# Issue-order hints on ScalarE, PE warm-up matmuls, and a new place for expert 0's routing work

A Trainium2 kernel in Tile, reviewed for correctness before it was run.

## The reference

~~~python
import jax, jax.numpy as jnp
from jax import lax
import numpy as np
D_MODEL = 1024
BATCH = 1
SEQ = 512
DEPTH = 1
D_MIX = D_MODEL
N_HEADS = 8
N_KV_HEADS = 2
HEAD_DIM = 64
D_ATTN = N_HEADS * HEAD_DIM
D_KV = N_KV_HEADS * HEAD_DIM
WINDOW = 128
BLOCK = 128
D_GMLP = D_MIX - D_ATTN
CHUNK = 128
N_GMLP_GROUPS = 8
GMLP_GROUP_DIM = D_GMLP // N_GMLP_GROUPS
D_IN = D_ATTN + 2 * D_KV + 2 * D_GMLP
N_EXPERTS = 16
CAPACITY_FACTOR = 2
D_FF_EXPERT = 2816
EPS = 1e-6
MASK_VALUE = -1e30
kernel_name = "hymba_ec_hybrid_encoder_block"
def rms_norm(x, g):
    xf = x.astype(jnp.float32)
    y = xf * lax.rsqrt(jnp.mean(xf * xf, axis=-1, keepdims=True) + EPS)
    return (y * g.astype(jnp.float32)).astype(x.dtype)
def layer_norm(x, g, b):
    xf = x.astype(jnp.float32)
    mu = jnp.mean(xf, axis=-1, keepdims=True)
    xc = xf - mu
    y = xc * lax.rsqrt(jnp.mean(xc * xc, axis=-1, keepdims=True) + EPS)
    return (y * g.astype(jnp.float32) + b.astype(jnp.float32)).astype(x.dtype)
def modulate(h, shift, scale):
    return h * (1 + scale[:, None, :]) + shift[:, None, :]
def alibi_slopes(n):
    return jnp.exp2(-8.0 * jnp.arange(1, n + 1, dtype=jnp.float32) / n)
def windowed_gqa(q, k, v, sink):
    b, s = q.shape[:2]
    nb = s // BLOCK
    g = N_HEADS // N_KV_HEADS
    qb = q.reshape(b, nb, BLOCK, N_KV_HEADS, g, HEAD_DIM)
    def band(t):
        tp = jnp.pad(t, ((0, 0), (BLOCK, BLOCK), (0, 0), (0, 0)))
        tp = tp.reshape(b, nb + 2, BLOCK, N_KV_HEADS, HEAD_DIM)
        return jnp.concatenate([tp[:, :-2], tp[:, 1:-1], tp[:, 2:]], axis=2)
    kb, vb = band(k), band(v)
    scores = jnp.einsum('bnqkgd,bnskd->bnkgqs', qb, kb).astype(jnp.float32) * (HEAD_DIM ** -0.5)
    blk = jnp.arange(nb)[:, None] * BLOCK
    q_pos = blk + jnp.arange(BLOCK)[None, :]
    k_pos = blk - BLOCK + jnp.arange(3 * BLOCK)[None, :]
    dist = jnp.abs(q_pos[:, :, None] - k_pos[:, None, :])
    valid = (dist <= WINDOW) & (k_pos[:, None, :] >= 0) & (k_pos[:, None, :] < s)
    slopes = alibi_slopes(N_HEADS).reshape(N_KV_HEADS, g)
    scores = scores - slopes[:, :, None, None] * dist[None, :, None, None].astype(jnp.float32)
    scores = jnp.where(valid[None, :, None, None], scores, MASK_VALUE)
    sink_l = sink.astype(jnp.float32).reshape(N_KV_HEADS, g)[:, :, None]
    m = jnp.maximum(scores.max(axis=-1), sink_l)
    p = jnp.exp(scores - m[..., None])
    denom = p.sum(axis=-1) + jnp.exp(sink_l - m)
    probs = (p / denom[..., None]).astype(v.dtype)
    out = jnp.einsum('bnkgqs,bnskd->bnqkgd', probs, vb)
    return out.reshape(b, s, D_ATTN)
def spatial_gating(u, v, ln_g, ln_b, w_s, b_s):
    b, s = v.shape[:2]
    nb = s // CHUNK
    vn = layer_norm(v, ln_g, ln_b).reshape(b, nb, CHUNK, N_GMLP_GROUPS, GMLP_GROUP_DIM)
    z = jnp.einsum('gts,bnsgc->bntgc', w_s, vn) + b_s.T[:, :, None]
    return u * z.reshape(b, s, D_GMLP)
def expert_choice_ffn(h, w_router, w_gate, w_up, w_down):
    b, s, d = h.shape
    cap = CAPACITY_FACTOR * s // N_EXPERTS
    aff = jax.nn.softmax((h @ w_router).astype(jnp.float32), axis=-1)
    gates, idx = lax.top_k(jnp.swapaxes(aff, 1, 2), cap)
    xs = jax.vmap(lambda hb, ib: hb[ib])(h, idx)
    hid = jax.nn.silu(jnp.einsum('becd,edf->becf', xs, w_gate)) * jnp.einsum('becd,edf->becf', xs, w_up)
    out = jnp.einsum('becf,efd->becd', hid, w_down) * gates[..., None].astype(h.dtype)
    return jax.vmap(lambda ob, ib: jnp.zeros((s, d), h.dtype).at[ib.reshape(-1)].add(ob.reshape(-1, d)))(out, idx)
def setup_inputs(seed: int = 0) -> dict:
    key = jax.random.key(seed)
    ks = jax.random.split(key, 24)
    nrm = jax.random.normal
    L, D = DEPTH, D_MODEL
    return {
        "x": nrm(ks[0], (BATCH, SEQ, D), jnp.float32),
        "c": nrm(ks[1], (BATCH, D), jnp.float32),
        "w_ada": nrm(ks[2], (L, D, 6 * D), jnp.float32) * (0.5 * D ** -0.5),
        "b_ada": 0.01 * nrm(ks[3], (L, 6 * D), jnp.float32),
        "norm_pre_mix": 1.0 + 0.1 * nrm(ks[4], (L, D), jnp.float32),
        "norm_post_mix": 1.0 + 0.1 * nrm(ks[5], (L, D), jnp.float32),
        "w_in": nrm(ks[6], (L, D, D_IN), jnp.float32) * D ** -0.5,
        "sink": 0.5 * nrm(ks[7], (L, N_HEADS), jnp.float32),
        "sgu_ln_g": 1.0 + 0.1 * nrm(ks[8], (L, D_GMLP), jnp.float32),
        "sgu_ln_b": 0.01 * nrm(ks[9], (L, D_GMLP), jnp.float32),
        "w_s": nrm(ks[10], (L, N_GMLP_GROUPS, CHUNK, CHUNK), jnp.float32) * CHUNK ** -0.5,
        "b_s": 1.0 + 0.1 * nrm(ks[11], (L, N_GMLP_GROUPS, CHUNK), jnp.float32),
        "norm_out_attn": 1.0 + 0.1 * nrm(ks[12], (L, D_ATTN), jnp.float32),
        "norm_out_gmlp": 1.0 + 0.1 * nrm(ks[13], (L, D_GMLP), jnp.float32),
        "w_out": nrm(ks[14], (L, D_MIX, D), jnp.float32) * D_MIX ** -0.5,
        "norm_pre_ffn": 1.0 + 0.1 * nrm(ks[15], (L, D), jnp.float32),
        "norm_post_ffn": 1.0 + 0.1 * nrm(ks[16], (L, D), jnp.float32),
        "w_router": nrm(ks[17], (L, D, N_EXPERTS), jnp.float32) * D ** -0.5,
        "w_gate": nrm(ks[18], (L, N_EXPERTS, D, D_FF_EXPERT), jnp.float32) * D ** -0.5,
        "w_up": nrm(ks[19], (L, N_EXPERTS, D, D_FF_EXPERT), jnp.float32) * D ** -0.5,
        "w_down": nrm(ks[20], (L, N_EXPERTS, D_FF_EXPERT, D), jnp.float32) * D_FF_EXPERT ** -0.5,
    }
def reference(x, c, w_ada, b_ada, norm_pre_mix, norm_post_mix, w_in, sink, sgu_ln_g, sgu_ln_b,
              w_s, b_s, norm_out_attn, norm_out_gmlp, w_out, norm_pre_ffn, norm_post_ffn,
              w_router, w_gate, w_up, w_down):
    b, s, _ = x.shape
    for l in range(DEPTH):
        mod = jax.nn.silu(c) @ w_ada[l] + b_ada[l]
        shift1, scale1, gate1, shift2, scale2, gate2 = jnp.split(mod, 6, axis=-1)
        h = modulate(rms_norm(x, norm_pre_mix[l]), shift1, scale1)
        proj = h @ w_in[l]
        q, k, v, zg = jnp.split(proj, [D_ATTN, D_ATTN + D_KV, D_ATTN + 2 * D_KV], axis=-1)
        attn = windowed_gqa(q.reshape(b, s, N_HEADS, HEAD_DIM),
                            k.reshape(b, s, N_KV_HEADS, HEAD_DIM),
                            v.reshape(b, s, N_KV_HEADS, HEAD_DIM), sink[l])
        u, vg = jnp.split(jax.nn.gelu(zg), 2, axis=-1)
        gm = spatial_gating(u, vg, sgu_ln_g[l], sgu_ln_b[l], w_s[l], b_s[l])
        mix = jnp.concatenate([rms_norm(attn, norm_out_attn[l]), rms_norm(gm, norm_out_gmlp[l])], axis=-1)
        x = x + gate1[:, None, :] * rms_norm(mix @ w_out[l], norm_post_mix[l])
        h2 = modulate(rms_norm(x, norm_pre_ffn[l]), shift2, scale2)
        y = expert_choice_ffn(h2, w_router[l], w_gate[l], w_up[l], w_down[l])
        x = x + gate2[:, None, :] * rms_norm(y, norm_post_ffn[l])
    return x
_drawn_inputs = setup_inputs
def setup_inputs(seed=0):
    import zlib
    import numpy as np
    out = dict(_drawn_inputs(seed))
    spreads = {}
    factors = {'sink': 6.305, 'sgu_ln_b': 17.039}
    for name, (base, spread) in spreads.items():
        noise = np.random.default_rng([zlib.crc32(name.encode()), seed]).standard_normal(out[name].shape)
        drawn = base * np.exp(spread * noise) if base else spread * noise
        out[name] = __import__('jax').numpy.asarray(drawn.astype(out[name].dtype))
    for name, factor in factors.items():
        out[name] = (out[name] * factor).astype(out[name].dtype)
    return out
~~~

## The kernel before

This version passed the check below.

Parts that the change does not touch are left out, as marked.

~~~python
from contextlib import ExitStack
import concourse.bass as bass
import concourse.tile as tile
from concourse import mybir
from concourse._compat import with_exitstack
F32 = mybir.dt.float32
F32R = mybir.dt.float32r
BF16 = mybir.dt.bfloat16
I32 = mybir.dt.int32
AF = mybir.ActivationFunctionType
OP = mybir.AluOpType
P = 128
S, D = 512, 1024
NB = S // P
KD = D // P
NH, NKV, HD = 8, 2, 64
DA = NH * HD
DKV = NKV * HD
DG = D - DA
NG = 8
DIN = DA + 2 * DKV + 2 * DG
NE = 16
FF = 2816
FH = FF // 2
CAP = 2 * S // NE
EPS = 1e-6
N1, N2 = 6, 3
RPAD = 248
_SET = dict(dynamic_dma_scratch_size=1024)
NJ = FH // P
LAG = 2
WPL = {0: 1, 1: 5, 2: 3, 3: 0}
ORDER = (0, 0, 0, 1, 2, 3)
SEQ = "d0 m1 q0 d1 m2 d2 m3 q1 d3 m4 q2 d4 m5 q3 d5 m6 q4 d6 m7 a0 q5 d7 a1 q6 a2 q7 a3"
U0 = 2
GS, RS = 20, 20
M3 = (10, 11, 12, 13, 15)
GV = 7
AE = (5, 11, 13)
YC = (10, 12, 14, 17)
HIP = (1, 3, 5, 7)
ZC = (7, 9, 11, 13)
XC = (13, 15, 17, 21)
OWS = (8, 9, 6, 7)
TINY = 2.0 ** -126
ALPHA = (2 / 3) ** 0.2
GUESS = 520466879.0
@with_exitstack
def encoder_block(ctx, tc, x, c, w_ada, b_ada, norm_pre_mix, norm_post_mix, w_in, sink, sgu_ln_g,
# ... lines 50 to 52 left out
    cp = ctx.enter_context(tc.tile_pool(name="cp", bufs=1))
    rs = ctx.enter_context(tc.tile_pool(name="rs", bufs=2))
    ps = ctx.enter_context(tc.tile_pool(name="ps", bufs=8, space=bass.MemoryType.PSUM))
    def phase(name, side, bufs=1):
        st = ExitStack()
        return st, st.enter_context(tc.tile_pool(name=name, bufs=bufs, side=side, reuse_waits="tile"))
# ... lines 59 to 61 left out
    def slot(shape, name="s"):
        return sl.tile([P] + shape, F32, name=name, tag="slot")
    def place(i, shape, dt, name):
        return cp.tile([P] + shape, dt, name=name, tag=f"place{i}")
    def bank(name="b"):
        return ps.tile([P, 512], F32, name=name, tag="bank")
# ... lines 68 to 71 left out
    prm = ea.tile([P, 2, P], F32, name="prm")
    prm2 = ea.tile([12, 2 * P], F32, name="prm2")
# ... lines 74 to 83 left out
    x_sb = cp.tile([P, NB, D], F32, name="x_sb")
# ... lines 85 to 101 left out
    def more_loads():
# ... lines 103 to 110 left out
        nsink = at.tile([P, NH], F32, name="nsink")
        nc.sync.dma_start(nsink, sink.to_broadcast([P, NH]))
        wr = cp.tile([P, KD, NE], F32, name="wr")
# ... lines 114 to 117 left out
        sgu = ea.tile([P, 2 * D], F32, name="sgu")
# ... lines 119 to 126 left out
    ident = cp.tile([P, P], F32, name="ident")
# ... lines 128 to 130 left out
    ones = cp.tile([P, 9], F32, name="ones")[:, 0:1]
    nc.gpsimd.memset(ones, 1.0)
    iota64 = cp.tile([P, CAP], F32, name="iota64")
    nc.gpsimd.iota(iota64, pattern=[[1, CAP]], base=0, channel_multiplier=0,
                   allow_small_or_imprecise_dtypes=True)
    before = cp.tile([P, 3 * P + S], BF16, name="before")
# ... lines 137 to 139 left out
    dist = at.tile([P, 3 * P], BF16, name="dist")
    qs = cp.tile([P, 4], F32, name="qs")
    for h in range(NH):
        nc.gpsimd.memset(qs[h // 4 * 64:h // 4 * 64 + 64, h % 4:h % 4 + 1], -HD ** -0.5 * 2.0 ** (h + 1))
    wsp = cp.tile([P, KD, 32], F32, name="wsp")
    nc.gpsimd.memset(wsp, 0.0)
    fold = cp.tile([P, NE], F32, name="fold")
    def t2k(shape, dt=F32, name="t2"):
        return ea.tile([P] + shape, dt, name=name, tag="t2", bufs=3)
# ... lines 149 to 158 left out
    def rsqrt(dst, h, n):
        i = rs.tile([P, n], I32, name="rs_i", tag=f"rs_i{min(n, 2)}", bufs=2 if n == 1 else 1)
        nc.vector.tensor_scalar(i, h.bitcast(I32), -0.5, GUESS, op0=OP.mult, op1=OP.add)
        y = i.bitcast(F32)
        t = rs.tile([P, n], F32, name="rs_t", tag=f"rs_t{min(n, 2)}", bufs=2 if n == 1 else 1)
        def square():
            if n == 1:
                nc.vector.scalar_tensor_tensor(t, y, h, y, op0=OP.mult, op1=OP.mult)
            else:
                nc.vector.tensor_tensor(t, y, y, op=OP.mult)
                nc.vector.tensor_tensor(t, t, h, op=OP.mult)
        square()
        p = rs.tile([P, n], F32, name="rs_p", tag=f"rs_y{min(n, 2)}")
        nc.vector.scalar_tensor_tensor(p, t, 5 / 3 / ALPHA ** 2, t, op0=OP.add, op1=OP.mult)
        z = rs.tile([P, n], F32, name="rs_y", tag=f"rs_y{min(n, 2)}")
        nc.vector.scalar_tensor_tensor(z, p, 1.25 / ALPHA ** 4, y, op0=OP.add, op1=OP.mult)
        y = z
        square()
        nc.vector.scalar_tensor_tensor(dst, t, 1.5, y, op0=OP.add, op1=OP.mult)
    def sumsq(dst, src, junk):
        nc.scalar.activation(junk, src, AF.Square, accum_out=dst)
    pc = [cp.tile([P, n], F32, name=f"pc{i}") for i, n in enumerate((64, 64))]
    def pcol(nm, k, n=1):
        i, r = col[nm]
        return pc[i][:, r + k:r + k + n]
    def param_cols(i, n):
        p = bank("pp")
        nc.tensor.transpose(p[:, :n], prm[:n, i], ident[:n, :n])
        nc.vector.tensor_copy(pc[i][:, :n], p[:, :n])
    param_cols(0, np0)
    cs = cp.tile([P, 8], F32, name="cs")
    nc.scalar.activation(cs, pcol("c", 0, 8), AF.Exp, scale=-1.0)
    nc.vector.tensor_scalar(cs, cs, 1.0, None, op0=OP.add)
    nc.vector.reciprocal(cs, cs)
    nc.vector.tensor_tensor(cs, cs, pcol("c", 0, 8), op=OP.mult)
    nc.vector.tensor_scalar(pcol("ba", 8, 8), pcol("ba", 8, 8), 1.0, None, op0=OP.add)
    pp = cp.tile([P, 2, 12], F32, name="pp2")
    def pair_cols():
        p = bank("pp")
        for i in range(2):
            nc.tensor.transpose(p[:, i * 12:(i + 1) * 12], prm2[:, i::2], ident[:12, :12])
        nc.vector.tensor_copy(pp, p[:, :24].rearrange("p (i r) -> p i r", i=2))
        nc.vector.tensor_scalar(pp[:, :, 4:8], pp[:, :, 4:8], 1.0, None, op0=OP.add)
    junk = ea.tile([P, D], BF16, name="junk")
    ssx = cp.tile([P, NB], F32, name="ssx")
    rx = cp.tile([P, NB], F32, name="rx")
    xT = [place(i, [4, S], F32, "xT") for i in range(2)]
    rxb = ea.tile([P, S], F32, name="rxb")
    def x_cols(b):
        for i in range(2):
            p = bank()
            for k in range(4):
                kk = i * 4 + k
                nc.tensor.transpose(p[:, k * P:(k + 1) * P], x_sb[:, b, kk * P:(kk + 1) * P], ident)
            o, v = xT[i][:, :, b * P:(b + 1) * P], p.rearrange("p (k t) -> p k t", k=4)
            if b < NB - 1:
                nc.vector.tensor_copy(o, v)
            else:
                nc.scalar.activation(o, v, AF.Copy)
    def x_rsqrt(b0, b1):
        v = ssx[:, b0:b1]
        nc.vector.tensor_scalar(v, v, -0.5 / D, -0.5 * EPS, op0=OP.mult, op1=OP.add)
        rsqrt(rx[:, b0:b1], v, b1 - b0)
    def x_norm():
        p = bank("rxp")
        for b in range(NB):
            nc.tensor.transpose(p[:, b * P:(b + 1) * P], rx[:, b:b + 1].to_broadcast([P, P]), ident)
        nc.scalar.activation(rxb, p, AF.Copy)
    s1 = cp.tile([P, 8], F32, name="s1")
    sh1 = cp.tile([P, 8], F32, name="sh1")
    hhp = [place(i, [2, S], F32R, "hh") for i in "az"] + [place(3, [4, S], F32R, "hh")]
    hlp = [place(4 + i, [4, S], F32R, "hl") for i in range(2)]
    hh = [hhp[k // 2][:, k % 2] if k < 4 else hhp[2][:, k - 4] for k in range(KD)]
    hl = [hlp[k // 4][:, k % 4] for k in range(KD)]
    def mod_rows(pm, col, w, n, first, last):
# ... lines 234 to 243 left out
    def mod1_rows(k):
# ... lines 245 to 250 left out
        rows = rs.tile([P, P], F32, name="rows", bufs=1)
        nc.vector.tensor_copy(rows, pm[:, :P])
        m = mod_cols(rows, P)[:, 0]
        ms = rs.tile([P, 2], F32, name="ms")
        nc.vector.reduce_sum(ms, m.rearrange("p (s r) -> p s r", s=2), axis=mybir.AxisListType.X)
        mod1_end(k, ms[:, 0:1], ms[:, 1:2])
    def mod1_end(k, shift, scale):
        nc.vector.scalar_tensor_tensor(s1[:, k:k + 1], scale, pcol("ba", 8 + k), pcol("npm", k), op0=OP.add, op1=OP.mult)
        nc.vector.tensor_tensor(sh1[:, k:k + 1], shift, pcol("ba", k), op=OP.add)
# ... lines 260 to 264 left out
    def wparts():
        return (ea.tile([P, 640], F32R, name="wh", bufs=3), ea.tile([P, 640], F32R, name="wl", bufs=3))
    def split(hi, lo, src):
        nc.scalar.activation(hi, src, AF.Copy)
        nc.gpsimd.tensor_tensor(lo, src, hi.bitcast(F32), op=OP.subtract)
# ... lines 270 to 285 left out
    G0 = cp.tile([P, D], F32, name="G0")
    mods = cp.tile([P, 4, 8], F32, name="mods")
    g1c, sh2, s2, g2c = (mods[:, i] for i in range(4))
    rb = cp.tile([P, NE], F32, name="rb")
    acc = {}
    def mod2(i, kk):
        t = slot([2, D], name="ada2")
        nc.sync.dma_start(t, ada[:, 2 * kk:2 * kk + 2, 2 + i])
        if kk == 0:
            acc[i] = (ea if i < 2 else at).tile([P, D], F32, name="racc")
        for r in range(2):
            k = 2 * kk + r
            if k == 0:
                nc.vector.tensor_scalar(acc[i], t[:, r], cs[:, k:k + 1], None, op0=OP.mult)
            else:
                nc.vector.scalar_tensor_tensor(acc[i], t[:, r], cs[:, k:k + 1], acc[i], op0=OP.mult, op1=OP.add)
    def mod2_sum(i):
        pm = bank("pm2")
        pairs = i in (1, 2)
        mod_rows(pm, ones, acc[i].rearrange("p (j w q) -> p j q w", j=4, q=2) if pairs else
                 acc[i].rearrange("p (j w) -> p j w", j=4), 256, True, True)
        nc.scalar.activation(acc[i][:, :256], pm[:, :256], AF.Copy)
    def mod2_cols(i):
        if i < 2:
# ... lines 310 to 312 left out
        mv = mods[:, i].rearrange("p (j q) -> p q j", j=4)
        nc.vector.tensor_tensor(mv, m, pp[:, :, 4 * (i - 1):4 * i] if pairs else
                                pcol("ba", 16 + 8 * i, 8).rearrange("p (j q) -> p q j", j=4), op=OP.add)
        if i == 0:
            nc.vector.tensor_tensor(g1c, g1c, pcol("pom", 0, 8), op=OP.mult)
            spread(G0, g1c)
        elif i == 2:
            nc.vector.tensor_tensor(mv, mv, pp[:, :, 8:12], op=OP.mult)
            pb = bank("pb")
            for k in range(KD):
                mod_rows(pb, sh2[:, k:k + 1], wr[:, k:k + 1].to_broadcast([P, 4, NE]), NE, k == 0, k == KD - 1)
            nc.vector.tensor_scalar(rb, pb[:, :NE], -1.0, None, op0=OP.mult)
            nc.vector.scalar_tensor_tensor(wsp[:, :, :NE], wr, -1.0, s2.unsqueeze(2).to_broadcast([P, KD, NE]),
                                           op0=OP.mult, op1=OP.mult)
        elif i == 3:
            nc.vector.tensor_tensor(g2c, g2c, pcol("pof", 0, 8), op=OP.mult)
    def spread(dst, cols):
        for i in range(2):
            p = bank("spr")
            for k in range(4):
                kk = i * 4 + k
                nc.tensor.matmul(p[:, k * P:(k + 1) * P], cols[:, kk:kk + 1].to_broadcast([P, P]), ident,
                                 start=True, stop=True)
            nc.scalar.activation(dst[:, i * 512:(i + 1) * 512], p, AF.Copy)
    for b in range(NB):
        sumsq(ssx[:, b:b + 1], x_sb[:, b], junk)
        if b == NB - 1:
            x_rsqrt(0, NB)
        x_cols(b)
    def emit(what, k):
        if what == "m":
            mod1_rows(k)
        elif what == "d":
            modulate(k)
        elif what == "q":
            if k == KD - 1:
                for i in range(2):
                    p = bank()
                    for g in range(4):
                        nc.tensor.transpose(p[:, g * P:(g + 1) * P], wst[:, i * 4 + g], ident)
                    nc.scalar.activation(wsT[:, i * 4:(i + 1) * 4], p.rearrange("p (g t) -> p g t", g=4), AF.Copy)
            qkv(k)
            if k == 0:
# ... lines 356 to 360 left out
            elif k == 6:
                load_gu("g", 1)
        else:
            mod2(0, k)
    emit("m", 0)
# ... lines 366 to 370 left out
    pair_cols()
    nc.vector.tensor_scalar(nsink, nsink, -1.0, None, op0=OP.mult)
    nc.vector.tensor_tensor(fold, ident[:, 0:16], ident[:, 32:48], op=OP.add)
    for j in (2, 3):
        nc.vector.tensor_tensor(fold, fold, ident[:, 32 * j:32 * j + 16], op=OP.add)
    qk = at.tile([P, 5, S], F32, name="qk")
    qT, kT = qk[:, 0:4], qk[:, 4]
    nc.vector.tensor_copy(kT, qkp[4])
    for m in range(4):
        nc.scalar.activation(qT[:, m], qkp[m], AF.Copy, scale=qs[:, m:m + 1])
    v_sb = at.tile([P, NB, DKV], F32, name="v_sb")
    vT = t2k([S])
# ... lines 383 to 386 left out
    def attn_scores(n, j):
# ... lines 388 to 390 left out
        pr = at.tile([P, 2, 3 * P + 1], F32, name="pr", bufs=LAG + 2)
        nc.gpsimd.tensor_copy(pr[:, :, w], nsink.rearrange("p (g j) -> p j g", j=4)[:, j])
        m = rs.tile([P, 2], F32, name="am", bufs=3)
        dn = rs.tile([P, 2], F32, name="dn", bufs=3)
        for g in range(2):
            h = g * 4 + j
            sp = bank("sp")
            nc.tensor.matmul(sp[:, :w], qT[g * 64:(g + 1) * 64, j, n * P:(n + 1) * P],
                             kT[g * 64:(g + 1) * 64, k0 * P:k1 * P], start=True, stop=True)
            nc.vector.tensor_tensor_reduce(out=pr[:, g, :w], in0=sp[:, :w], in1=dist[:, off:off + w],
                                           scale=2.0 ** -(h + 1), scalar=nsink[:, h:h + 1], op0=OP.add, op1=OP.min,
                                           accum_out=m[:, g:g + 1])
            nc.scalar.activation(pr[:, g, :w + 1], pr[:, g, :w + 1], AF.Exp, bias=m[:, g:g + 1], scale=-1.0,
                                 accum_out=dn[:, g:g + 1])
        nc.vector.reciprocal(dn, dn)
        for g in range(2):
            nc.gpsimd.tensor_scalar(pr[:, g, :w], pr[:, g, :w], dn[:, g:g + 1], 0.0, op0=OP.mult, op1=OP.add)
        probs[n, j] = pr
    pTs = {}
    def attn_out(n, j):
        k0, k1 = max(0, n - 1), min(NB, n + 2)
        nk = k1 - k0
        if j == 0 or (n, j) == (NB - 1, 2):
            po[n, j] = bank("po")
        else:
            po[n, j] = po[n, j - 1]
        for g in range(2):
            if j % 2 == 0:
                pTs[g] = at.tile([P, 3, 2, P], F32, name="pT", tag="pT", bufs=2)
            pt = bank("ptr")
            for i in range(nk):
                nc.tensor.transpose(pt[:, i * P:(i + 1) * P], probs[n, j][:, g, i * P:(i + 1) * P], ident)
            o, v = pTs[g][:, :nk, j % 2], pt[:, :nk * P].rearrange("p (i q) -> p i q", i=nk)
            if g:
                nc.vector.tensor_copy(o, v)
            else:
                nc.scalar.activation(o, v, AF.Copy)
        if j % 2:
            for i in range(nk):
# ... lines 430 to 434 left out
    def mix_parts(b, i):
        if (b, i) not in mix:
            mix[b, i] = place("az"[i], [2, 4 * P], F32R, "mix")
        return mix[b, i][:, 0], mix[b, i][:, 1]
    sqs, pva = {}, {}
    rav = cp.tile([P, 3, NB], F32, name="rav")
    ra, rz, vg = (rav[:, i] for i in range(3))
    def attn_end(n, j0, j1):
        mh, ml = mix_parts(n, 0)
        c, p = slice(j0 * P, j1 * P), po[n, j0]
        nc.scalar.activation(mh[:, c], p[:, c], AF.Copy)
        nc.vector.tensor_tensor(ml[:, c], p[:, c], mh[:, c].bitcast(F32), op=OP.subtract)
        if j0 == 0:
            sqs[n] = at.tile([P, S], F32, name="sq") if n < NB - 1 else place("z", [S], F32, "sq")
        nc.scalar.activation(sqs[n][:, c], p[:, c], AF.Square)
    def attn_var(n):
# ... lines 451 to 454 left out
        v = rs.tile([P, 1], F32, name="vv")
        nc.vector.tensor_scalar(v, p[:, 0:1], -0.5 / DA, -0.5 * EPS, op0=OP.mult, op1=OP.add)
        rsqrt(ra[:, n:n + 1], v, 1)
    def gate_norm():
        mv = rs.tile([P, NB, 2], F32, name="mv", bufs=1)
        for b in range(NB):
            st = rs.tile([P, 6], F32, name="st")
# ... lines 462 to 464 left out
        h = rs.tile([P, NB], F32, name="hv", bufs=1)
        nc.vector.tensor_scalar(h, mv[:, :, 1], EPS, -0.5, op0=OP.add, op1=OP.mult)
        r = rs.tile([P, NB], F32, name="rln", bufs=1)
# ... lines 468 to 471 left out
    def spatial():
        for g in range(0, NG, 2):
# ... lines 474 to 477 left out
            for r in range(2):
                u = us[0][:, :, (g + r) * 64:(g + r + 1) * 64]
                nc.vector.scalar_tensor_tensor(u, pz[:, r * 256:(r + 1) * 256].rearrange("p (b c) -> p b c", b=NB),
                                               pcol("bs", g + r), u, op0=OP.add, op1=OP.mult)
    def gmlp_var():
        for b in range(NB):
            sumsq(vg[:, b:b + 1], us[0][:, b], ow.tile([P, S], BF16, name="jk"))
        nc.vector.tensor_scalar(vg, vg, -0.5 / DG, -0.5 * EPS, op0=OP.mult, op1=OP.add)
        rsqrt(rz, vg, NB)
    def gmlp_cols(b):
        z = us[0][:, b]
        p = bank("mx")
        for k in range(4):
            nc.tensor.transpose(p[:, k * P:(k + 1) * P], z[:, k * P:(k + 1) * P], ident)
        mh, ml = mix_parts(b, 1)
        nc.scalar.activation(mh, p, AF.Copy)
        nc.vector.tensor_tensor(ml, p, mh.bitcast(F32), op=OP.subtract)
    pacc = {}
    def unit(s, k):
        if k == 0:
            pacc[s] = [bank("p" + s) for _ in range(NB)]
        wh, wl = (w[:, :512] for w in wparts())
        split(wh, wl, w_gu[s, k // 4][:, k % 4])
        for b in range(NB):
            t = slice(b * P, (b + 1) * P)
            mm3(pacc[s][b], hh[k][:, t], hl[k][:, t], wh, wl, k == 0, k == KD - 1)
    def v_rows():
        pv = bank("pv")
        for b in range(NB):
            nc.tensor.transpose(pv[:, b * P:(b + 1) * P], vT[:, b * P:(b + 1) * P], ident)
        nc.vector.tensor_copy(v_sb.rearrange("p b d -> p (b d)"), pv)
    def gelu(s, dst):
        for b in range(NB):
            nc.scalar.activation(dst[:, b], pacc[s][b], AF.Gelu_apprx_tanh)
    for k in range(KD):
        unit("g", k)
        if k == 0:
            v_rows()
        mod2(1 + k // 4, k % 4)
        if k == 2:
            mod2_cols(0)
        if k in (0, 3):
            load_gu("u", k // 3)
    gelu("g", vn)
    for k in range(U0):
        unit("u", k)
        if k == 0:
            mod2_cols(1)
            gate_norm()
    wo = {}
    def out_weights(kk):
        t = slot([2, D], name="wo")
        if kk < 2:
            for g in range(2):
                r0 = g * 256 + kk * P
                nc.sync.dma_start(t[g * HD:(g + 1) * HD], w_out[0, r0:r0 + P, :].rearrange("(j d) f -> d j f", d=HD))
        else:
            nc.sync.dma_start(t, rows_of(w_out[0, kk * 256:(kk + 1) * 256, :]))
        for r in range(2):
            k = kk * 2 + r
            g = pcol("noa", k) if k < 4 else pcol("nog", k - 4)
            if k in WPL:
                w = place(WPL[k], [2, D], F32R, "wo")
                pieces = [(w[:, 0], w[:, 1], slice(0, D))]
                wo[k] = [(w[:, 0, c], w[:, 1, c]) for c in (slice(0, S), slice(S, D))]
            elif k < KD - 1:
                w = wz[k - 4]
                pieces = [(w[:, :D], w[:, D:2 * D], slice(0, D))]
                wo[k] = [(w[:, c:c + S], w[:, D + c:D + c + S]) for c in (0, S)]
            else:
                w = [t[:, 2 * D:2 * D + S] for t in wz] + [ow.tile([P, S], F32R, name="wz7")]
                wo[k] = [(w[0], w[1]), (w[2], w[3])]
                pieces = [(w[0], w[1], slice(0, S)), (w[2], w[3], slice(S, D))]
            for hi, lo, c in pieces:
                if k in HIP:
                    nc.gpsimd.tensor_scalar(hi, t[:, r, c], g, 0.0, op0=OP.mult, op1=OP.add)
                else:
                    nc.scalar.activation(hi, t[:, r, c], AF.Copy, scale=g)
                nc.vector.scalar_tensor_tensor(lo, t[:, r, c], g, hi.bitcast(F32), op0=OP.mult, op1=OP.subtract)
    aff = cp.tile([P, NB, NE], F32, name="aff")
    afs = cp.tile([P, NB, NE], F32, name="afs")
    r2 = cp.tile([P, NB], F32, name="r2")
    pyb, ty, ssy = {}, {}, {}
    def project(b, hf, k0, k1):
        i = k0 // 4
        if k0 % 4 == 0:
            pyb[b, i, hf] = bank("py")
        p = pyb[b, i, hf]
        mh, ml = mix_parts(b, i)
        for k in range(k0, k1):
            wh, wl = wo[k][hf]
            t = slice(k % 4 * P, (k % 4 + 1) * P)
            mm3(p, mh[:, t], ml[:, t], wh, wl, k % 4 == 0, k % 4 == 3)
    def project_z(b, hf):
        project(b, hf, 4, KD)
        ty[b, hf] = ow.tile([P, S], F32, name="ty", bufs=2) if hf else us[0][:, b]
        nc.scalar.activation(ty[b, hf], pyb[b, 1, hf], AF.Copy, scale=rz[:, b:b + 1])
    def residual(b, hf):
        if hf == 0:
            ssy[b] = rs.tile([P, 2], F32, name="ss")
        ss, t = ssy[b], ty[b, hf]
        nc.vector.scalar_tensor_tensor(t, pyb[b, 0, hf], ra[:, b:b + 1], t, op0=OP.mult, op1=OP.add)
        sumsq(ss[:, hf:hf + 1], t, ow.tile([P, S], BF16, name="jk"))
        if b == NB - 1:
            ty[b, hf] = us[0][:, hf]
        nc.vector.tensor_tensor(ty[b, hf], t, G0[:, hf * 512:(hf + 1) * 512], op=OP.mult)
        if hf == 0:
            nc.vector.tensor_scalar(ss[:, 0:1], ss[:, 0:1], -0.5 / D, -0.5 * EPS, op0=OP.mult, op1=OP.add)
            return
        v = rs.tile([P, 1], F32, name="vv")
        nc.vector.scalar_tensor_tensor(v, ss[:, 1:2], -0.5 / D, ss[:, 0:1], op0=OP.mult, op1=OP.add)
        r = rs.tile([P, 1], F32, name="rr", bufs=4)
        rsqrt(r, v, 1)
        for h in range(2):
            xb = x_sb[:, b, h * 512:(h + 1) * 512]
            done["x2"] = nc.vector.scalar_tensor_tensor(xb, ty[b, h], r, xb, op0=OP.mult, op1=OP.add)
    done = {}
    def keep_warm(m, n):
        with tc.issue_after(m.ins):
            p = bank("warm")
            for _ in range(n):
                nc.tensor.matmul(p, before[:, :P], before[:, :S], start=True, stop=True)
    hTs, lts = {}, {}
    def x2_cols(b):
        xb = x_sb[:, b]
        jk = ow.tile([P, S], BF16, name="jk")
        hTs[b] = hT = ow.tile([P, KD, P], F32, name="hT")
        ss = rs.tile([P, 2], F32, name="ss", tag="ss2")
        for i in range(2):
            sumsq(ss[:, i:i + 1], xb[:, i * S:(i + 1) * S], jk)
        for i in range(2):
            p = bank("ph")
            for k in range(4):
                c0 = (2 * i + k // 2) * 2 * P
                nc.tensor.transpose(p[:, k * P:(k + 1) * P], xb[:, c0 + k % 2:c0 + 2 * P:2], ident)
            pv = p.rearrange("p (k t) -> p k t", k=4)
            if i:
                nc.vector.tensor_copy(hT[:, 4:8], pv)
            else:
                nc.scalar.activation(hT[:, 0:4], pv, AF.Copy)
        nc.vector.tensor_scalar(ss[:, 0:1], ss[:, 0:1], -0.5 / D, -0.5 * EPS, op0=OP.mult, op1=OP.add)
        v = rs.tile([P, 1], F32, name="vv")
        nc.vector.scalar_tensor_tensor(v, ss[:, 1:2], -0.5 / D, ss[:, 0:1], op0=OP.mult, op1=OP.add)
        rsqrt(r2[:, b:b + 1], v, 1)
    def logits(b):
# ... lines 623 to 628 left out
        lts[b] = rs.tile([P, P], F32, name="rows", bufs=1)
        nc.scalar.activation(lts[b], pl[:, :P], AF.Copy)
    def affinity(b):
        pl2 = bank("pl2")
# ... lines 633 to 635 left out
        lg = rs.tile([P, NE], F32, name="lg")
        nc.vector.scalar_tensor_tensor(lg, pl2[:, :NE], r2[:, b:b + 1], rb, op0=OP.mult, op1=OP.add)
        mx = rs.tile([P, 1], F32, name="mx")
        m = nc.vector.tensor_reduce(mx, lg, axis=mybir.AxisListType.X, op=OP.min)
        sm = rs.tile([P, 1], F32, name="sm")
# ... lines 641 to 650 left out
    def at_step(i, *fs):
        todo.setdefault(i, []).extend(fs)
    def swap():
        nonlocal ow, closeO, s2p, closeW
        closeE.close()
        closeW, s2p = phase("s2p", "left", N2)
        closeO, ow = phase("outw", "left")
        wz.extend(s2p.tile([P, FF], F32R, name="wz", tag="slot") for _ in range(3))
    for k in range(U0, KD):
        at_step(k - U0, (unit, "u", k))
    at_step(4, (mod2_sum, 2))
    at_step(5, (mod2_cols, 2))
    at_step(KD - U0, (gelu, "u", us[0]), (spatial,), (swap,))
    at_step(GV, (gmlp_var,))
    for k in range(4):
# ... lines 666 to 669 left out
    for n in range(NB):
# ... lines 671 to 673 left out
        if n < NB - 1:
# ... lines 675 to 677 left out
            at_step(AE[n], (attn_end, n, 0, 4))
        else:
            at_step(y0 - 1, (attn_end, n, 0, 2))
            at_step(y0, (attn_end, n, 2, 4), (project, n, 0, 0, 2), (attn_var, n), (project, n, 1, 0, 2))
            at_step(y0 + 1, (project, n, 0, 2, 4), (project, n, 1, 2, 4))
            at_step(y0 + 2, (residual, n, 0))
            at_step(y0 + 3, (residual, n, 1))
        for i, f in enumerate(((x2_cols, n), (logits, n), (affinity, n))):
            at_step(XC[n] + i, f)
    def gate2():
        nonlocal t3, G1
        t3 = place(3, [2048], F32, "ex")
        G1 = t3[:, D:]
        spread(G1, g2c)
    def rank_cols():
        p, r = bank("rt"), rs.tile([P, NB], F32, name="part", bufs=1)
        for b in range(NB - 1):
            nc.tensor.transpose(p[:, b * P:(b + 1) * P], afs[:, b, 0:1].to_broadcast([P, P]), ident)
        part.extend((p, r))
        rank_part(0, done["x2"])
    def rank_part(b, m):
        p, r = part
        o = (NB - 1 - b) * P
        with tc.issue_after(m.ins):
            nc.vector.scalar_tensor_tensor(us[0][:, 2 + b % 2, :3 * P], p[:, :3 * P], afs[:, b, 0:1], before[:, o:o + 3 * P],
                                           op0=OP.subtract, op1=OP.is_gt, accum_out=r[:, b:b + 1])
    t3 = G1 = None
    part = []
    at_step(GS, (gate2,))
    at_step(RS, (rank_cols,))
    for i in range(4 * NB + LAG + 8):
        if i < 16:
            attn_scores(i // 4, i % 4)
        if LAG <= i < LAG + 16:
            attn_out((i - LAG) // 4, (i - LAG) % 4)
        for f, *a in todo.get(i, ()):
            f(*a)
        if i == LAG + 15:
            closeA.close()
    for c in (closeO, closeW, closeS):
        c.close()
    wp = [ctx.enter_context(tc.tile_pool(name=f"w{i}", bufs=n, side=side, reuse_waits="tile"))
          for i, (n, side) in enumerate(((3, "left"), (1, "left"), (1, "right"), (1, "left")))]
    w4 = ctx.enter_context(tc.tile_pool(name="w4", bufs=1, side="right", reuse_waits="tile"))
    w5 = ctx.enter_context(tc.tile_pool(name="w5", bufs=1, side="right", reuse_waits="tile"))
    nch = [0]
    CH = 2 * FF
    def chunk(ap, shape=(2 * FF,), cuts=(0, 2 * FF)):
# ... lines 726 to 728 left out
        t = wp[n].tile([P, 2 * FF + RPAD] if n == 2 else [P] + list(shape), F32, name="w", tag="slot")
        if n == 2:
            t = t[:, :shape[0]]
        for c0, c1 in zip(cuts, cuts[1:]):
            nc.sync.dma_start(t[:, c0:c1], ap[:, c0:c1])
        return t
    t0 = place(4, [2048], F32, "ex")
    t2, t4 = (place(i, [2 * S], F32, "ex") for i in "az")
# ... lines 737 to 741 left out
    XS, GC, OT, Y, rk = {}, {}, {}, [], {}
    def ranks(e, p, dst, rows, c0, c1, junk):
        for b in rows:
            o = (NB - 1 - b) * P
            nc.vector.scalar_tensor_tensor(junk[:, :c1 - c0], p[:, c0:c1], afs[:, b, e:e + 1],
                                           before[:, o + c0:o + c1], op0=OP.subtract, op1=OP.is_gt,
                                           accum_out=dst[:, b:b + 1])
            yield b
    def aff_rows(e, p, blocks):
        for b in blocks:
            m = nc.tensor.transpose(p[:, b * P:(b + 1) * P], afs[:, b, e:e + 1].to_broadcast([P, P]), ident)
        return m
    def route(e):
        rk[e] = rank = rs.tile([P, NB], F32, name="rank")
# ... lines 756 to 789 left out
    def route_back(e):
# ... lines 791 to 797 left out
        gc = rs.tile([P, 1], F32, name="gc")
# ... lines 799 to 806 left out
    NW = [512, 512, FH - 1024]
    CUTS = (0, FH + 512, 2 * FH + 1024, 2 * FF)
    MORD = (0, 2, 1, 3)
    def in_places(ap):
        out = []
        for i, (c0, c1) in zip((0, 1, 5), zip(CUTS, CUTS[1:])):
            t = place(i, [2048], F32, "w")
            nc.sync.dma_start(t[:, :c1 - c0], ap[:, c0:c1])
            out.append((t, c0, c1))
        return out
    def pair(w, e, j):
        return w[0, e, MORD[j] * 2 * P:(MORD[j] + 1) * 2 * P, :].rearrange("(p i) f -> p (i f)", i=2)
    def loads(e, w):
        for j in range(4):
            yield [(chunk(pair(w, e, j)), 0, 2 * FF)]
    def first_loads():
# ... lines 823 to 825 left out
        t = w4.tile([P, FF], F32, name="w")
# ... lines 827 to 829 left out
        for t in (w5.tile([P, FH - 1024], F32, name="w"), G0, hid):
# ... lines 831 to 834 left out
        u.append([(chunk(pair(w_up, 0, 3)), 0, 2 * FF)])
        return iter(g), iter(u)
    def up_proj(e, its):
        pb = [bank("pf") for _ in range(3)]
        for j, parts in enumerate(its):
            for i in range(2):
                for n in range(3):
                    for h in range(2):
                        o = i * FF + h * FH + n * 512
                        t, c0 = next((t, c0) for t, c0, c1 in parts if c0 <= o < c1)
                        nc.tensor.matmul(pb[n][h * 64:(h + 1) * 64, :NW[n]], XS[e][:, 2 * MORD[j] + i],
                                         t[:, o - c0:o - c0 + NW[n]], start=(j == 0 and i == 0),
                                         stop=(j == 3 and i == 1))
        return pb
    hT = oe = None
    def hidden(e, between):
        nonlocal hT, oe
        gates, ups = first if e == 0 else (loads(e, w_gate), loads(e, w_up))
        pg = up_proj(e, gates)
        for n in range(3):
            nc.scalar.activation(hid[:, n * 512:n * 512 + NW[n]], pg[n][:, :NW[n]], AF.Silu)
        between()
        pu = up_proj(e, ups)
        if e == 0:
            t1 = place(5, [2048], F32, "ex")
            hT, oe = t1[:, :FH].rearrange("p (j t) -> p j t", j=NJ), t1[:, 1536:2048]
        for n in range(3):
            hs = hid[:, n * 512:n * 512 + NW[n]]
            nc.vector.tensor_tensor(hs, pu[n][:, :NW[n]], hs, op=OP.mult)
        hv = hid.rearrange("p (c j) -> p j c", j=NJ)
        for j0 in range(0, NJ, 4):
            n = min(4, NJ - j0)
            p = bank("pht")
            for j in range(n):
                nc.tensor.transpose(p[:, j * P:(j + 1) * P], hv[:, j0 + j], ident)
            nc.scalar.activation(hT[:, j0:j0 + n], p.rearrange("p (j t) -> p j t", j=4)[:, :n], AF.Copy)
    def y_part(b, h):
        return Y[b // 2][:, b % 2, h * 512:(h + 1) * 512]
    def expert(e, between):
        hidden(e, between)
        pd = bank("pd")
        down(e, pd)
        nc.vector.tensor_scalar(oe, pd, GC[e], None, op0=OP.mult)
        if e == 0:
            Y.extend(place(i, [2, D], F32, "y") for i in range(2))
        for b in range(NB):
            for dh in range(2):
                p = bank("pys")
                nc.tensor.matmul(p, OT[e][dh * 64:(dh + 1) * 64, b * P:(b + 1) * P], oe[dh * 64:(dh + 1) * 64, :],
                                 start=True, stop=True)
                yb = y_part(b, dh)
                if e == 0:
                    nc.vector.tensor_copy(yb, p)
                else:
                    nc.vector.tensor_tensor(yb, p, yb, op=OP.add)
    def down(e, pd, pieces=1):
        nk = NJ * D // CH
        for h in range(2):
            wd = w_down[0, e, h * FH:(h + 1) * FH, :].rearrange("(p j) d -> p (j d)", j=NJ)
            for q in range(nk):
                n = pieces if h else 1
                cuts = [min(CH, -(-CH // 512 // n) * 512 * i) for i in range(n + 1)]
                t = chunk(wd[:, q * CH:(q + 1) * CH], (CH,), cuts)
                for o in range(0, CH, 512):
                    j, dh = divmod((q * CH + o) // 512, 2)
                    nc.tensor.matmul(pd[dh * 64:(dh + 1) * 64, :], hT[:, j, h * CAP:(h + 1) * CAP], t[:, o:o + 512],
                                     start=(h == 0 and j == 0), stop=(h == 1 and j == NJ - 1))
    def last_expert(e):
        gap = t0[:, FH:1536]
        gt = gap[:, 0:2 * NB].rearrange("p (b n) -> p b n", n=2)
# ... lines 905 to 909 left out
        def between():
            nc.vector.tensor_tensor(oh, iota64.unsqueeze(1).to_broadcast([P, NB, CAP]),
                                    rk[e].unsqueeze(2).to_broadcast([P, NB, CAP]), op=OP.is_equal)
            nc.gpsimd.tensor_copy(oh2, oh.unsqueeze(2).to_broadcast([P, NB, 2, CAP]))
            nc.vector.tensor_copy(gt[:, :, 0], aff[:, :, e])
            pg = bank("pgc")
# ... lines 916 to 919 left out
            nc.vector.tensor_copy(fd, tg[:, 1:2])
            nc.vector.tensor_scalar(fd[64:], tg[64:, 1:2], 1.0, None, op0=OP.add)
            nc.vector.tensor_copy(idx, fd)
            for dst, src in ((Yc, lambda b, c: Y[b // 2][:, b % 2, c]), (Xc, lambda b, c: x_sb[:, b, c])):
                pc_ = bank("pcr")
                for b in range(NB):
                    for h in range(2):
                        nc.tensor.matmul(pc_[h * CAP:(h + 1) * CAP, :], oh[:, b], src(b, slice(h * S, (h + 1) * S)),
                                         start=(b == 0), stop=(b == NB - 1))
                nc.scalar.activation(dst, pc_, AF.Copy)
            for h in range(2):
                nc.gpsimd.tensor_copy(G1c[h * 64:(h + 1) * 64], G1[h * 64:(h + 1) * 64, h * S:(h + 1) * S])
                nc.vector.tensor_tensor(fold2[:, h * 64:(h + 1) * 64], ident[:, :64], ident[:, 64:], op=OP.add)
            ssf = rs.tile([P, 2, NB], F32, name="ssf")
            for b in range(NB):
                for h in range(2):
                    sumsq(ssf[:, h, b:b + 1], y_part(b, h), scr)
            v = rs.tile([P, NB], F32, name="vf")
            nc.vector.tensor_tensor(v, ssf[:, 0], ssf[:, 1], op=OP.add)
            nc.vector.tensor_scalar(v, v, -0.5 / D, -0.5 * EPS, op0=OP.mult, op1=OP.add)
            r = rs.tile([P, NB], F32, name="rf")
# ... lines 941 to 952 left out
        ss = rs.tile([P, 1], F32, name="ss", tag="ss1")
# ... lines 954 to 957 left out
        v = rs.tile([P, 1], F32, name="vv")
        nc.vector.tensor_scalar(v, pv[:, 0:1], -0.5 / D, -0.5 * EPS, op0=OP.mult, op1=OP.add)
        r = rs.tile([P, 1], F32, name="rr", bufs=4)
# ... lines 961 to 969 left out
_INS = ['x', 'c', 'w_ada', 'b_ada', 'norm_pre_mix', 'norm_post_mix', 'w_in', 'sink', 'sgu_ln_g', 'sgu_ln_b',
        'w_s', 'b_s', 'norm_out_attn', 'norm_out_gmlp', 'w_out', 'norm_pre_ffn', 'norm_post_ffn', 'w_router',
        'w_gate', 'w_up', 'w_down']
_OUTS = [((1, 512, 1024), 'float32')]
def kernel(**inputs):
# ... lines 975 to 981 left out
    for name in _INS:
        a = _np.ascontiguousarray(inputs[name])
        arrays[f"in_{name}_dram"] = a
        args.append(nc.dram_tensor(f"in_{name}_dram", a.shape, _mybir.dt.from_np(a.dtype), kind="ExternalInput").ap())
    for i, (shape, dtype) in enumerate(_OUTS):
        dt = _mybir.dt.from_np(_np.dtype(dtype))
        args.append(nc.dram_tensor(f"out_{i}_dram", shape, dt, kind="ExternalOutput").ap())
# ... lines 989 to 994 left out
~~~

## The change

The change shapes the schedule and leaves the arithmetic alone. Ordering edges keep the second Gelu burst together between two runs of attention Exp activations, and the `G1` copies go behind the last residual square, so that ScalarE changes tables less often and serves the critical path first. Five dummy matmuls keep TensorE busy around the rank transposes, and the `u` units of each attention step are traced ahead of `attn_out`. For expert 0 the routing callback moves from between the gate and up projections to the middle of the down projection.

~~~diff
--- before.py
+++ after.py
@@ -1,5 +1,5 @@
-from contextlib import ExitStack
+from contextlib import ExitStack, nullcontext
 import concourse.bass as bass
 import concourse.tile as tile
 from concourse import mybir
 from concourse._compat import with_exitstack
@@ -175,9 +175,9 @@
         y = z
         square()
         nc.vector.scalar_tensor_tensor(dst, t, 1.5, y, op0=OP.add, op1=OP.mult)
     def sumsq(dst, src, junk):
-        nc.scalar.activation(junk, src, AF.Square, accum_out=dst)
+        return nc.scalar.activation(junk, src, AF.Square, accum_out=dst)
     pc = [cp.tile([P, n], F32, name=f"pc{i}") for i, n in enumerate((64, 64))]
     def pcol(nm, k, n=1):
         i, r = col[nm]
         return pc[i][:, r + k:r + k + n]
@@ -186,9 +186,9 @@
         nc.tensor.transpose(p[:, :n], prm[:n, i], ident[:n, :n])
         nc.vector.tensor_copy(pc[i][:, :n], p[:, :n])
     param_cols(0, np0)
     cs = cp.tile([P, 8], F32, name="cs")
-    nc.scalar.activation(cs, pcol("c", 0, 8), AF.Exp, scale=-1.0)
+    done = {"exp": nc.scalar.activation(cs, pcol("c", 0, 8), AF.Exp, scale=-1.0)}
     nc.vector.tensor_scalar(cs, cs, 1.0, None, op0=OP.add)
     nc.vector.reciprocal(cs, cs)
     nc.vector.tensor_tensor(cs, cs, pcol("c", 0, 8), op=OP.mult)
     nc.vector.tensor_scalar(pcol("ba", 8, 8), pcol("ba", 8, 8), 1.0, None, op0=OP.add)
@@ -325,16 +325,17 @@
             nc.vector.scalar_tensor_tensor(wsp[:, :, :NE], wr, -1.0, s2.unsqueeze(2).to_broadcast([P, KD, NE]),
                                            op0=OP.mult, op1=OP.mult)
         elif i == 3:
             nc.vector.tensor_tensor(g2c, g2c, pcol("pof", 0, 8), op=OP.mult)
-    def spread(dst, cols):
+    def spread(dst, cols, after=None):
         for i in range(2):
             p = bank("spr")
             for k in range(4):
                 kk = i * 4 + k
                 nc.tensor.matmul(p[:, k * P:(k + 1) * P], cols[:, kk:kk + 1].to_broadcast([P, P]), ident,
                                  start=True, stop=True)
-            nc.scalar.activation(dst[:, i * 512:(i + 1) * 512], p, AF.Copy)
+            with tc.issue_after(after.ins) if after else nullcontext():
+                nc.scalar.activation(dst[:, i * 512:(i + 1) * 512], p, AF.Copy)
     for b in range(NB):
         sumsq(ssx[:, b:b + 1], x_sb[:, b], junk)
         if b == NB - 1:
             x_rsqrt(0, NB)
@@ -399,10 +400,11 @@
                              kT[g * 64:(g + 1) * 64, k0 * P:k1 * P], start=True, stop=True)
             nc.vector.tensor_tensor_reduce(out=pr[:, g, :w], in0=sp[:, :w], in1=dist[:, off:off + w],
                                            scale=2.0 ** -(h + 1), scalar=nsink[:, h:h + 1], op0=OP.add, op1=OP.min,
                                            accum_out=m[:, g:g + 1])
-            nc.scalar.activation(pr[:, g, :w + 1], pr[:, g, :w + 1], AF.Exp, bias=m[:, g:g + 1], scale=-1.0,
-                                 accum_out=dn[:, g:g + 1])
+            with tc.issue_after(done["gelu"].ins) if "gelu" in done else nullcontext():
+                done["exp"] = nc.scalar.activation(pr[:, g, :w + 1], pr[:, g, :w + 1], AF.Exp, bias=m[:, g:g + 1],
+                                                   scale=-1.0, accum_out=dn[:, g:g + 1])
         nc.vector.reciprocal(dn, dn)
         for g in range(2):
             nc.gpsimd.tensor_scalar(pr[:, g, :w], pr[:, g, :w], dn[:, g:g + 1], 0.0, op0=OP.mult, op1=OP.add)
         probs[n, j] = pr
@@ -506,10 +508,13 @@
         for b in range(NB):
             nc.tensor.transpose(pv[:, b * P:(b + 1) * P], vT[:, b * P:(b + 1) * P], ident)
         nc.vector.tensor_copy(v_sb.rearrange("p b d -> p (b d)"), pv)
     def gelu(s, dst):
-        for b in range(NB):
-            nc.scalar.activation(dst[:, b], pacc[s][b], AF.Gelu_apprx_tanh)
+        with tc.issue_after(done["exp"].ins) if s == "u" else nullcontext():
+            for b in range(NB):
+                m = nc.scalar.activation(dst[:, b], pacc[s][b], AF.Gelu_apprx_tanh)
+        if s == "u":
+            done["gelu"] = m
     for k in range(KD):
         unit("g", k)
         if k == 0:
             v_rows()
@@ -576,9 +581,9 @@
         if hf == 0:
             ssy[b] = rs.tile([P, 2], F32, name="ss")
         ss, t = ssy[b], ty[b, hf]
         nc.vector.scalar_tensor_tensor(t, pyb[b, 0, hf], ra[:, b:b + 1], t, op0=OP.mult, op1=OP.add)
-        sumsq(ss[:, hf:hf + 1], t, ow.tile([P, S], BF16, name="jk"))
+        done["sq"] = sumsq(ss[:, hf:hf + 1], t, ow.tile([P, S], BF16, name="jk"))
         if b == NB - 1:
             ty[b, hf] = us[0][:, hf]
         nc.vector.tensor_tensor(ty[b, hf], t, G0[:, hf * 512:(hf + 1) * 512], op=OP.mult)
         if hf == 0:
@@ -590,9 +595,8 @@
         rsqrt(r, v, 1)
         for h in range(2):
             xb = x_sb[:, b, h * 512:(h + 1) * 512]
             done["x2"] = nc.vector.scalar_tensor_tensor(xb, ty[b, h], r, xb, op0=OP.mult, op1=OP.add)
-    done = {}
     def keep_warm(m, n):
         with tc.issue_after(m.ins):
             p = bank("warm")
             for _ in range(n):
@@ -687,13 +691,14 @@
     def gate2():
         nonlocal t3, G1
         t3 = place(3, [2048], F32, "ex")
         G1 = t3[:, D:]
-        spread(G1, g2c)
+        spread(G1, g2c, done["sq"])
     def rank_cols():
         p, r = bank("rt"), rs.tile([P, NB], F32, name="part", bufs=1)
         for b in range(NB - 1):
-            nc.tensor.transpose(p[:, b * P:(b + 1) * P], afs[:, b, 0:1].to_broadcast([P, P]), ident)
+            m = nc.tensor.transpose(p[:, b * P:(b + 1) * P], afs[:, b, 0:1].to_broadcast([P, P]), ident)
+        keep_warm(m, 5)
         part.extend((p, r))
         rank_part(0, done["x2"])
     def rank_part(b, m):
         p, r = part
@@ -707,11 +712,11 @@
     at_step(RS, (rank_cols,))
     for i in range(4 * NB + LAG + 8):
         if i < 16:
             attn_scores(i // 4, i % 4)
-        if LAG <= i < LAG + 16:
-            attn_out((i - LAG) // 4, (i - LAG) % 4)
-        for f, *a in todo.get(i, ()):
+        outs = [(attn_out, (i - LAG) // 4, (i - LAG) % 4)] if LAG <= i < LAG + 16 else []
+        work = todo.get(i, [])
+        for f, *a in [w for w in work if w[0] is unit] + outs + [w for w in work if w[0] is not unit]:
             f(*a)
         if i == LAG + 15:
             closeA.close()
     for c in (closeO, closeW, closeS):
@@ -852,9 +857,10 @@
         gates, ups = first if e == 0 else (loads(e, w_gate), loads(e, w_up))
         pg = up_proj(e, gates)
         for n in range(3):
             nc.scalar.activation(hid[:, n * 512:n * 512 + NW[n]], pg[n][:, :NW[n]], AF.Silu)
-        between()
+        if e:
+            between()
         pu = up_proj(e, ups)
         if e == 0:
             t1 = place(5, [2048], F32, "ex")
             hT, oe = t1[:, :FH].rearrange("p (j t) -> p j t", j=NJ), t1[:, 1536:2048]
@@ -872,9 +878,9 @@
         return Y[b // 2][:, b % 2, h * 512:(h + 1) * 512]
     def expert(e, between):
         hidden(e, between)
         pd = bank("pd")
-        down(e, pd)
+        down(e, pd, between=None if e else between)
         nc.vector.tensor_scalar(oe, pd, GC[e], None, op0=OP.mult)
         if e == 0:
             Y.extend(place(i, [2, D], F32, "y") for i in range(2))
         for b in range(NB):
@@ -886,13 +892,15 @@
                 if e == 0:
                     nc.vector.tensor_copy(yb, p)
                 else:
                     nc.vector.tensor_tensor(yb, p, yb, op=OP.add)
-    def down(e, pd, pieces=1):
+    def down(e, pd, pieces=1, between=None):
         nk = NJ * D // CH
         for h in range(2):
             wd = w_down[0, e, h * FH:(h + 1) * FH, :].rearrange("(p j) d -> p (j d)", j=NJ)
             for q in range(nk):
+                if between and h and q == 0:
+                    between()
                 n = pieces if h else 1
                 cuts = [min(CH, -(-CH // 512 // n) * 512 * i) for i in range(n + 1)]
                 t = chunk(wd[:, q * CH:(q + 1) * CH], (CH,), cuts)
                 for o in range(0, CH, 512):
~~~

## The check

The check is the build for the chip, then a run in the instruction-level simulator with its race detector on. The run must end, and the outputs must be finite and agree with the reference within bounds. The ways it can end:

A. it passes
B. a data race: two accesses to the same memory (SBUF, PSUM or DRAM) that nothing orders, a PSUM bank conflict among them
C. a semaphore race: a wait that different increments can meet, or an increment or clear that is not ordered with a wait and can change what the wait sees
D. deadlock or hang: instructions wait on each other for ever, whether the build finds the cycle, the simulator stops, or the run times out
E. NaN or inf turns up in an output or on the way
F. wrong values: finite, but they differ from the reference by more than the check allows
G. a read of memory that was never written or still holds another tile's data, or an access out of bounds
H. the build refuses the kernel: no space, an operand or instruction that the hardware rules do not allow, or a check of the builder such as low-precision accumulation
I. the chip stops the program with an error

## The review, before the run

**Ordering edges, the first risk for deadlock.** Every new edge points to an instruction traced earlier.
- `gelu("u", ...)` runs at step `KD - U0` = 6. By then `attn_scores(1, 2)` of the same step has set `done["exp"]`.
- Exps of steps 7 to 15 point back to `done["gelu"]`. At steps 0 to 6 the key is absent and `nullcontext()` is used.
- `spread(G1, g2c, done["sq"])` runs at step 20. `residual(3, 1)` is at YC[3]+3 = 20 and was appended first, so the key exists.
- Both ends of each of these edges are `nc.scalar.activation`, so the edge orders one in-order queue and needs no semaphore. Trace order remains a valid schedule. Data waits are still generated by Tile.

**PSUM banks while Gelu is held back.** `pacc["u"]` holds 4 of the 8 banks through step 6. The step-6 Exp needs two `sp` banks. `po[0]` ends with `attn_end(0, 0, 4)` at AE[0] = 5, so by trace order at least 4 banks are free. The Exp never needs a bank that the held Gelu must release.

**Loop reorder.** Units 2 to 7 run at steps 0 to 5 and allocate no bank, because `pacc` is made at k == 0, before the loop. They use only `wh`/`wl` with three buffers. `attn_out` neither reads their results nor allocates a `place` tile. `attn_end` at step 5 takes place "a", whose `hh` held k = 0 and 1, already consumed before the loop. The other todo items keep their order. `w[0] is unit` compares the same closure, and `swap` at step 6 still follows all units.

**Warm matmuls.** `keep_warm(m, 5)` adds one `warm` bank after `rt`. Its five matmuls have `start=True, stop=True`, read the initialised `before`, and nobody reads the result. `rt` lives from step 20 beyond the last `rank_part` at 23. Beside it, up to step 23, come short-lived banks: two `spr`, two `warm`, two `ph`, `pl`, `pl2`. Only `rt` must persist, so 8 suffice. `m` is the last PE transpose, the same kind of handle that `aff_rows` returns.

**The moved `between()`, the place that deserves least trust**, since its body is partly hidden.
- It runs once for e = 0: `hidden` skips it, and `down` calls it at h == 1, q == 0. For e ≥ 1 `down` gets None. The last expert (15) still calls it in `hidden`.
- `GC[0]` and `OT[0]` are read after `down` returns, and `XS[1]` in `hidden(1)`. All come after the callback, whichever of them it produces.
- At the old place `XS[0]` and `hid` were still live, so the callback could not overwrite them. At e = 0 `hT` and `oe` were still None, so it cannot have used those as scratch either.
- `pd` now stays open across the callback. That leaves 7 banks for short routing steps. The callback's matmuls go to other banks, so a `first_mm` there cannot clear `pd`'s bits. The Trainium skill, page "PSUM — Partial Sum Buffer", limits that clear to one bank in the written quadrants.
- The weight chunks keep their order among themselves as long as the callback loads none; expert 0's gate and up loads were already traced in `first_loads`.

**Python.** `done` is created before all its users, and the later `done = {}` is removed, so nothing is wiped. `sumsq` now returns its instruction. `nullcontext` is imported. The conditional `with` expressions parse as intended.

**Space and numerics.** There is no new SBUF tile. Operands, dtypes and the order within every accumulation group are unchanged. The dummy bank reaches no output.

Chances: A 90%, B 1%, C 1%, D 3%, E 0.5%, F 1.5%, G 1%, H 1.5%, I 0.5%.
Forecast: A

## The result

The version passed the check. It also gave the right result on a Trainium2 chip.

## An earlier try

An earlier version of this change read memory that it had not written, or went out of bounds:

~~~text
RuntimeError: Attempt to read data for psum tensor po_1153 (id: 58) accessed memory that's potentially conflicting with
  - pg_774 (line 67, id: 40)
~~~

From that version to this one:

~~~diff
--- before.py
+++ after.py
@@ -395,19 +395,19 @@
         dn = rs.tile([P, 2], F32, name="dn", bufs=3)
         for g in range(2):
             h = g * 4 + j
             sp = bank("sp")
             nc.tensor.matmul(sp[:, :w], qT[g * 64:(g + 1) * 64, j, n * P:(n + 1) * P],
                              kT[g * 64:(g + 1) * 64, k0 * P:k1 * P], start=True, stop=True)
             nc.vector.tensor_tensor_reduce(out=pr[:, g, :w], in0=sp[:, :w], in1=dist[:, off:off + w],
                                            scale=2.0 ** -(h + 1), scalar=nsink[:, h:h + 1], op0=OP.add, op1=OP.min,
                                            accum_out=m[:, g:g + 1])
-            with tc.issue_after(done["gelu"].ins):
+            with tc.issue_after(done["gelu"].ins) if "gelu" in done else nullcontext():
                 done["exp"] = nc.scalar.activation(pr[:, g, :w + 1], pr[:, g, :w + 1], AF.Exp, bias=m[:, g:g + 1],
                                                    scale=-1.0, accum_out=dn[:, g:g + 1])
         nc.vector.reciprocal(dn, dn)
         for g in range(2):
             nc.gpsimd.tensor_scalar(pr[:, g, :w], pr[:, g, :w], dn[:, g:g + 1], 0.0, op0=OP.mult, op1=OP.add)
         probs[n, j] = pr
     pTs = {}
     def attn_out(n, j):
         k0, k1 = max(0, n - 1), min(NB, n + 2)
@@ -503,21 +503,23 @@
         for b in range(NB):
             t = slice(b * P, (b + 1) * P)
             mm3(pacc[s][b], hh[k][:, t], hl[k][:, t], wh, wl, k == 0, k == KD - 1)
     def v_rows():
         pv = bank("pv")
         for b in range(NB):
             nc.tensor.transpose(pv[:, b * P:(b + 1) * P], vT[:, b * P:(b + 1) * P], ident)
         nc.vector.tensor_copy(v_sb.rearrange("p b d -> p (b d)"), pv)
     def gelu(s, dst):
-        with tc.issue_after(done["exp"].ins):
+        with tc.issue_after(done["exp"].ins) if s == "u" else nullcontext():
             for b in range(NB):
-                done["gelu"] = nc.scalar.activation(dst[:, b], pacc[s][b], AF.Gelu_apprx_tanh)
+                m = nc.scalar.activation(dst[:, b], pacc[s][b], AF.Gelu_apprx_tanh)
+        if s == "u":
+            done["gelu"] = m
     for k in range(KD):
         unit("g", k)
         if k == 0:
             v_rows()
         mod2(1 + k // 4, k % 4)
         if k == 2:
             mod2_cols(0)
         if k in (0, 3):
             load_gu("u", k // 3)
@@ -707,19 +709,19 @@
     t3 = G1 = None
     part = []
     at_step(GS, (gate2,))
     at_step(RS, (rank_cols,))
     for i in range(4 * NB + LAG + 8):
         if i < 16:
             attn_scores(i // 4, i % 4)
         outs = [(attn_out, (i - LAG) // 4, (i - LAG) % 4)] if LAG <= i < LAG + 16 else []
         work = todo.get(i, [])
-        for f, *a in work + outs if i < KD - U0 else outs + work:
+        for f, *a in [w for w in work if w[0] is unit] + outs + [w for w in work if w[0] is not unit]:
             f(*a)
         if i == LAG + 15:
             closeA.close()
     for c in (closeO, closeW, closeS):
         c.close()
     wp = [ctx.enter_context(tc.tile_pool(name=f"w{i}", bufs=n, side=side, reuse_waits="tile"))
           for i, (n, side) in enumerate(((3, "left"), (1, "left"), (1, "right"), (1, "left")))]
     w4 = ctx.enter_context(tc.tile_pool(name="w4", bufs=1, side="right", reuse_waits="tile"))
     w5 = ctx.enter_context(tc.tile_pool(name="w5", bufs=1, side="right", reuse_waits="tile"))
~~~

## Why

**The loop order, which an earlier try decides.** The earlier version traced `work + outs if i < KD - U0 else outs + work`, that is, all todo items ahead of `attn_out` at steps 0 to 5.

`AE[0]` is 5, so `attn_end(0, 0, 4)` is a todo item of step 5. With `LAG = 2`, step 5's `attn_out` has index 3, which is `attn_out(0, 3)`. Block 0 keeps one `po` tile for j = 0 to 3, through `po[n, j] = po[n, j - 1]`. `attn_end` reads all 512 columns of it.

The branch `if j % 2:` handles heads in pairs. Its body is partly left out, but it fits that j = 3 fills the second half. In the earlier version `attn_end` therefore read `po` before its last columns had been written. Tile orders accesses by trace order, so no semaphore could put the later write before the earlier read.

The tool reported that the read of `po_1153` was "potentially conflicting with" `pg_774`. `pg` is the name that `bank("p" + s)` gives the accumulators of the first Gelu. The unwritten columns still belonged to one of them.

The passing version moves only the units forward: `[w for w in work if w[0] is unit] + outs + [w for w in work if w[0] is not unit]`. After `attn_scores(1, 1)`, step 5 becomes `unit("u", 7)`, `attn_out(0, 3)`, then the rest, with `attn_end` among it. Nothing in the code shown makes moving a unit harmful. It reads `hh`, `hl` and weights, and accumulates into `pacc["u"]`, allocated before the loop at k == 0.

**The Gelu and Exp edges.** `gelu("u", us[0])` runs at step 6, after `attn_scores(1, 2)` of that step set `done["exp"]`. The Exps of steps 0 to 6 get no edge, because `"gelu" in done` is still false. Those from step 7 on point back to the last Gelu. Each edge runs from a later to an earlier ScalarE instruction, so the edges agree with trace order and cannot form a cycle among themselves. A handle in `done` is what a traced instruction returned, so these edges cannot point forward; looking up a key that is not yet set, without the `in done` guard that the Exp edge has, would raise an error in Python instead.

**The `G1` copies.** `spread(G1, g2c, done["sq"])` puts only the activation inside `issue_after`. The square is also on ScalarE, so the edge applies. `t3` and the `spr` banks keep their data waits.

**Warm matmuls.** `keep_warm(m, 5)` receives the last transpose, a TensorE instruction, as its matmuls are. They write their own `warm` bank with `start=True, stop=True`, and no code shown reads it. Writing into `rt` instead would have destroyed the ranks' input (not run).

**The moved callback.** For e = 0 `hidden` skips it, and `down` calls it once, under `h and q == 0`. For later experts `down` receives None. The first visible reads of routing results after it, `GC[e]` and `OT[e]` in `expert`, come once `down` has returned. `pd` is a separate bank and a local of `expert`, so routing matmuls that write banks of their own do not touch its accumulation group.

**Not settled.** The callback's body and parts of `route` are left out, so its safety at the new place rests on the pass. The earlier try also held the `g` Gelu behind an Exp and every attention Exp behind a Gelu. The edge on the `g` Gelu and those on the Exps of steps 0 to 6 were removed together with the loop order, and nothing shows whether they would have passed alone. No timing is shown for any of the hints.

## On a chip

This version also gave the right result on a Trainium2 chip. The simulator's refusal of stale bytes has no counterpart shown on the chip: the Trainium skill, page "PSUM — Partial Sum Buffer", says that bytes a matmul does not write keep their old data and stay readable by VectorE and ScalarE, so the earlier try could have read old `pg` sums with no error there (not run).

## The review in hindsight

The forecast was right. The edge analysis holds: step 6 sets `done["exp"]` before the Gelu, and each Gelu, Exp and `G1` edge points to an earlier ScalarE instruction.

The loop reorder was judged correctly but argued briefly. The review says "`attn_out` neither reads their results nor allocates a `place` tile" and "The other todo items keep their order." Neither sentence spells out the relation that matters: whether `attn_end(0, 0, 4)` still follows `attn_out(0, 3)`. That pair shares step 5, and the earlier try broke exactly there. Working out `i - LAG` = 3 at step 5 and comparing it with `AE[0] = 5` shows that `attn_end` must stay behind `outs` at step 5. The same holds at step 13, where `attn_out(2, 3)` meets `AE[2] = 13`.

The review had the number 5 in hand but used it only for the bank count and for the release of place "a". The change itself was safe, so the conclusion stands, with one link of the argument left implicit.

## What to carry to other kernels

When a change reorders the calls inside one loop step, list every producer and consumer that falls in the same step, with the indices worked out, and check that each consumer is still traced after its producer. Tile's waits follow trace order, so a consumer traced too early reads the slot's previous contents; nothing makes it wait for a later write. For ordering hints, check that both ends sit on the same engine, that the stored handle already exists where it is used, and that it names the instruction meant.
